# A change to a kernel

A Trainium2 kernel in Tile for eight cores. Each change is traced through the code before it is run; then its result is given, and at the end why.

## The inputs

From the reference program:

~~~python
D_MODEL = 1024
BATCH = 1
SEQ = 1024
DEPTH = 1
GRID_W = 64
CTX_LEN = 256
MIX_WIDTH = D_MODEL
POOL_WIDTH = MIX_WIDTH // 2
S5_WIDTH = MIX_WIDTH - POOL_WIDTH
POOL_WINDOWS = (2, 4, 8, 16)
N_POOL_GROUPS = len(POOL_WINDOWS)
POOL_CH = POOL_WIDTH // N_POOL_GROUPS
S5_GROUP = 16
S5_GROUPS = S5_WIDTH // S5_GROUP
S5_STATE = 64
D_FF = 2816
N_MOD = 9
EPS = 1e-6
DT_MIN = 1e-3
DT_MAX = 1e-1
kernel_name = "hybrid_pool_s5_macaron_dit_layer"
_drawn_inputs = setup_float32
def setup_float32(seed: int = 0) -> dict:
    key = jax.random.key(0)
    ks = jax.random.split(key, 24)
    f32 = jnp.float32
    D, F, G, P = D_MODEL, D_FF, S5_GROUPS, S5_STATE
    nrm = lambda k, shape, s: jax.random.normal(k, shape, f32) * s
    n_idx = jnp.arange(P, dtype=f32)
    log_dt = jax.random.uniform(ks[14], (DEPTH, 2, G), f32, math.log(DT_MIN), math.log(DT_MAX))
    return {
        "x": nrm(ks[0], (BATCH, SEQ, D), 1.0),
        "c": nrm(ks[1], (BATCH, D), 1.0),
        "ctx": nrm(ks[2], (BATCH, CTX_LEN, D), 1.0),
        "c_ctx": nrm(ks[3], (D,), 1.0),
        "norm_g": 1.0 + nrm(ks[4], (DEPTH, 3, D), 0.02),
        "w_ada": nrm(ks[5], (DEPTH, D, N_MOD * D), 0.5 * D ** -0.5),
        "b_ada": nrm(ks[6], (DEPTH, N_MOD * D), 0.01),
        "ffn_w1": nrm(ks[7], (DEPTH, 2, D, F), D ** -0.5),
        "ffn_w3": nrm(ks[8], (DEPTH, 2, D, F), D ** -0.5),
        "ffn_w2": nrm(ks[9], (DEPTH, 2, F, D), F ** -0.5),
        "w_in": nrm(ks[10], (DEPTH, D, MIX_WIDTH), D ** -0.5),
        "pool_w": nrm(ks[11], (DEPTH, N_POOL_GROUPS, POOL_CH, POOL_CH), POOL_CH ** -0.5),
        "pool_scale": 1.0 + nrm(ks[12], (DEPTH, POOL_WIDTH), 0.02),
        "s5_a_re": -0.5 + nrm(ks[13], (DEPTH, 2, G, P), 0.01),
        "s5_a_im": math.pi * n_idx + nrm(ks[15], (DEPTH, 2, G, P), 0.01),
        "s5_log_dt": log_dt,
        "s5_b_re": nrm(ks[16], (DEPTH, G, P, S5_GROUP), (2.0 * S5_GROUP) ** -0.5),
        "s5_b_im": nrm(ks[17], (DEPTH, G, P, S5_GROUP), (2.0 * S5_GROUP) ** -0.5),
        "s5_c_re": nrm(ks[18], (DEPTH, 2, G, S5_GROUP, P), (2.0 * P) ** -0.5),
        "s5_c_im": nrm(ks[19], (DEPTH, 2, G, S5_GROUP, P), (2.0 * P) ** -0.5),
        "s5_d": nrm(ks[20], (DEPTH, S5_WIDTH), 1.0),
        "s5_w_glu": nrm(ks[21], (DEPTH, S5_WIDTH, S5_WIDTH), S5_WIDTH ** -0.5),
        "w_out": nrm(ks[22], (DEPTH, MIX_WIDTH, D), MIX_WIDTH ** -0.5),
        "final_g": 1.0 + nrm(ks[23], (D,), 0.02),
    }
def setup_float32(seed=0):
    import zlib
    import numpy as np
    out = dict(_drawn_inputs(seed))
    spreads = {}
    factors = {'ctx': 64.0,
     'c_ctx': 64.0,
     'norm_g': 8.0,
     'b_ada': 5.814,
     'pool_scale': 70.92,
     's5_a_re': 64.0,
     's5_a_im': 51.872,
     's5_log_dt': 63.64,
     's5_b_re': 64.0,
     's5_b_im': 64.0,
     's5_c_re': 64.0,
     's5_c_im': 64.0,
     'final_g': 25.312,
     's5_d': 3.399,
     's5_w_glu': 4.553}
    for name, (base, spread) in spreads.items():
        noise = np.random.default_rng([zlib.crc32(name.encode()), seed]).standard_normal(out[name].shape)
        drawn = base * np.exp(spread * noise) if base else spread * noise
        out[name] = __import__('jax').numpy.asarray(drawn.astype(out[name].dtype))
    for name, factor in factors.items():
        out[name] = (out[name] * factor).astype(out[name].dtype)
    return out
def setup_inputs():
    return {k: jnp.asarray(v).astype(jnp.bfloat16) for k, v in setup_float32(0).items()}
~~~

## The kernel

This version passes the check below. Parts that the changes do not touch are left out, as marked.

~~~python
import math
import numpy as np
import ml_dtypes
from concourse import mybir
import concourse.bass as bass
from concourse.replica_groups import PhysicalAddress, get_dma_mask_from_physical, logical_to_physical_core_id
AF = mybir.ActivationFunctionType
ALU = mybir.AluOpType
AX = mybir.AxisListType
BF = mybir.dt.bfloat16
F32 = mybir.dt.float32
G = [list(range(8))]
ALL8 = ("core_a", "core_b", "hbm")
MAGIC = 12582912.0
TWO_PI = 6.283184
EPS = 1e-6
UP = [(0, 256), (256, 384), (640, 384), (1024, 384)]
DN = [(0, 2), (2, 3), (5, 3), (8, 3)]
def input_shard_spec():
    return {
        "x": (None, ALL8[:2], None),
        "ctx": (None, ALL8[:2], None),
# ... lines 23 to 37 left out
def _win(n, w):
    lo = w // 2
    hi = w - 1 - lo
    m = np.zeros((n, n))
    for t in range(n):
        a, b = max(t - lo, 0), min(t + hi + 1, n)
        m[t, a:b] = 1.0 / (b - a)
    return m
def _pool_table():
    t = np.zeros((4, 128, 192), np.float32)
    for k, w in enumerate((2, 4, 8, 16)):
        wr, wc = _win(16, w), _win(64, w)
        for p in range(128):
            for R in range(8):
                t[k, p, R * 16:R * 16 + 16] = wr[:, 2 * R + p // 64]
            t[k, p, 128:192] = wc[:, p % 64]
    return t.reshape(512, 192)
def _bc(ap, axis, n):
    ap = ap.unsqueeze(axis)
    shape = list(ap.shape)
    shape[axis] = n
    return ap.to_broadcast(shape)
def kernel(tc, ins, outs):
    nc = tc.nc
    out = outs[0]
    V, S, P, T = nc.vector, nc.scalar, nc.gpsimd, nc.tensor
    ET = mybir.EngineType
    def mask_to(src_phys, dst_phys):
        return get_dma_mask_from_physical(src_phys, dst_phys)
    def ppair(cc, out_ap, in_ap, sem):
        n = 0
        for arm in tc.SwitchCoreId([ET.Pool], n=128):
            me = arm.logical
            peer = me - me % 8 + ((me % 8) ^ 1)
            pp = logical_to_physical_core_id(peer, arm.node_id_4, trn_type="TRN2")
            pa = PhysicalAddress.from_phys(pp)
            mask = mask_to(arm.pa.phys, pp)
            n = bin(mask).count("1")
            cc.remote_dma(out_ap, in_ap, remote_sem=sem, pid=pa.pnc, routing_id=pa.rid, dma_engine_mask=mask)
        return n
    stream_no = [0]
    def stream():
        stream_no[0] += 1
        return "s%d" % stream_no[0]
    def pair_send(dst, src):
        with tc.collective(replica_groups=G, shared_outs=[dst], sems=1, stream=stream()) as cc:
            (recv,) = cc.sems
            n = ppair(cc, dst, src, recv)
            cc.wait_inc(recv, n, acquire=[dst])
    def all_gather(dst, src):
        with tc.collective(replica_groups=G, shared_outs=[dst], sems=1, stream=stream()) as cc:
            (recv,) = cc.sems
            cc.remote_dma_broadcast_einops(dst, src, remote_sem=recv, repeat="R p f -> S p R f")
            cc.wait_inc(recv, 16, acquire=[dst])
    def all_to_all(dst, src):
        with tc.collective(replica_groups=G, shared_outs=[dst], sems=1, stream=stream()) as cc:
            (recv,) = cc.sems
            cc.remote_dma_broadcast_einops(dst, src, remote_sem=recv, rearrange="R p S f -> S p R f")
            cc.wait_inc(recv, 16, acquire=[dst])
# ... lines 97 to 99 left out
    steps_d = nc.inline_tensor(np.tile(steps, (128, 1)), name="steps_c")
    with tc.sbuf_pool(name="sb", bufs=1) as sb, tc.psum_pool(name="ps", bufs=2) as ps, \
            tc.manual_schedule(engines={ET.PE, ET.Activation, ET.DVE, ET.SP}):
        def t_(shape, dt, name, tag=None):
            return sb.tile(shape, dt, name=name, tag=tag or name)
        cnt = [0]
        def p_(tag, shape=(128, 512), dt=F32):
            cnt[0] += 1
            return ps.tile(list(shape), dt, name="p%s%d" % (tag, cnt[0]), tag=tag)
        def act_set(n):
            S.preload_act_table_set(n)
        LNEXP, SILU, GELU = "natural_log_exp_and_others", "silu_and_others", "gelu_apprx_tanh_and_others"
        def rsqrt_(o, i, e=EPS, eng=V, after=None):
            a = eng.tensor_scalar(out=o, in0=i, scalar1=e, scalar2=None, op0=ALU.add)
            if after is not None:
                dep(a, after)
            return P.tensor_tensor(out=o, in0=o, in1=mhalf[:].to_broadcast(list(o.shape)), op=ALU.pow)
        def dep(a, b):
            tc.add_manual_dep(a.ins, b.ins.name, mybir.DependencyInfo(mybir.DependencyClass.Sync, mybir.DependencyReason.DATA), reason="pace")
        wq = []
        def ld(o, i, after=None, depth=2):
            d = nc.sync.dma_start(out=o, in_=i)
            if len(wq) >= depth:
                dep(d, wq[-depth])
            if after is not None:
                dep(d, after)
            wq.append(d)
        def rows(ap, o, n):
            return ap.rearrange("(k p) f -> p k f", p=128)[:, o:o + n, :]
        def cols(ap, o, n):
            return ap.rearrange("(k p) f -> p k f", p=128)[:, :, o:o + n]
        def w2_slice(w2p, m):
            for i, (o, n) in enumerate(DN[:len(w2p)]):
                if o <= m < o + n:
                    return w2p[i][:, m - o, :]
        act_set(SILU)
        ident = t_([128, 128], BF, "ident")
        vecs = t_([100, 128], BF, "vecs")
        vec2 = t_([68, 128], BF, "vec2")
# ... lines 139 to 149 left out
        wB = [t_([128, 8, n], BF, "w3a%d" % i, "wB%d" % i) for i, (o, n) in enumerate(UP)]
        w2a = [t_([128, n, 1024], BF, "w2a%d" % i, "wC%d" % i) for i, (o, n) in enumerate(DN)]
        pt = [t_([128, n, 1024], BF, "pt%d" % i, "wD%d" % i) for i, (o, n) in enumerate(DN[:3])]
        D = nc.sync.dma_start
        D(out=wada[:, 0:2048], in_=ins["w_ada"][0, :, 0:2048])
        D(out=ccol[:, 0:1], in_=ins["c"].rearrange("o p -> p o"))
        D(out=ccol[:, 1:2], in_=ins["c_ctx"].rearrange("(p o) -> p o", o=1))
        D(out=ident[:], in_=ident_d[:, :])
        pa_ = nc.scalar.partition_id()
        ja = pa_ % 2
        S.dma_start(out=x_own[:], in_=ins["x"][0, bass.ds(ja * 128, 128), :])
        S.dma_start(out=x_oth[:], in_=ins["x"][0, bass.ds((1 - ja) * 128, 128), :])
# ... lines 162 to 169 left out
        def vec2_loads():
            D(out=vec2[0:4, :], in_=ins["s5_a_re"][0].rearrange("d (q g) p -> (d q) (g p)", g=2))
            D(out=vec2[4:8, :], in_=ins["s5_a_im"][0].rearrange("d (q g) p -> (d q) (g p)", g=2))
            D(out=vec2[32:34, 0:32], in_=ins["s5_d"][0].rearrange("(a c) -> a c", a=2))
            D(out=vec2[64:68, 0:2], in_=ins["s5_log_dt"][0].rearrange("d (q g) -> (d q) g", g=2))
# ... lines 175 to 194 left out
        def warm(n):
            wm = p_("a")
            for i in range(n):
                T.matmul(wm[:], wz[:, 0:128], wz[:], start=True, stop=True)
        warm(7)
        V.memset(halfpi[:], math.pi / 2)
# ... lines 201 to 213 left out
        def ada_mm(pp, c0, n, lo=0):
            for i in range(lo, lo + n):
                T.matmul(pp[:, i, :], wada[:, (c0 + i) * 128:(c0 + i + 1) * 128], sc[:], start=True, stop=True)
        def ada_part(c0, n, nm, pp=None):
            if pp is None:
                pp = p_("c", (128, n, 2))
                ada_mm(pp, c0, n)
            part = t_([128, n * 2], F32, "part" + nm)
            parts.append(V.tensor_copy(part[:], pp[:].rearrange("p a b -> p (a b)")))
            every = t_([128, 8, n * 2], F32, "every" + nm)
            all_gather(every[:], part[:])
            def fin():
                red.append(V.tensor_reduce(out=mod[:, c0:c0 + n, :].rearrange("p a b -> p (a b)"), in_=every[:].rearrange("p r x -> p x r"), axis=AX.X, op=ALU.add))
                V.tensor_add(mod[:, c0:c0 + n, :], mod[:, c0:c0 + n, :], _bc(vt[:, c0:c0 + n], 2, 2))
            return fin
# ... lines 229 to 235 left out
        S.activation(out=junk[:], in_=x_own[:], func=AF.Square, scale=1.0 / 32, accum_out=ss[:, 0:1])
        V.scalar_tensor_tensor(out=junk2[:], in0=x_oth[:], scalar=1.0 / 1024, in1=x_oth[:], op0=ALU.mult, op1=ALU.mult, accum_out=ss[:, 1:2])
        S.activation(out=junk[0:64, :], in_=x_ctx[:], func=AF.Square, scale=1.0 / 32, accum_out=ss[0:64, 2:3])
        tr_own = p_("b", (128, 8, 128), BF)
        tr_ctx = p_("c", (128, 8, 32), BF)
        for k in range(8):
            T.transpose(tr_own[:, k, :], x_own[:, k * 128:(k + 1) * 128], ident[:])
        for k in range(8):
            T.transpose(tr_ctx[:, k, :], x_ctx[0:32, k * 128:(k + 1) * 128], ident[0:32, 0:32])
        warm(1)
        vt_ps = p_("d", (128, 100), BF)
        T.transpose(vt_ps[:], vecs[:], ident[0:100, 0:100])
        r0 = rsqrt_(rs[:, 0:1], ss[:, 0:1], eng=P)
        rsqrt_(rs[:, 1:3], ss[:, 1:3], eng=P, after=r0)
        V.tensor_copy(vt[:, 0:100], vt_ps[:])
        warm(3)
        fin1()
        xT = t_([128, 8, 160], F32, "xT")
        dgr = t_([128, 3, 128], BF, "dgr", "xn_own")
        for i in range(3):
            n = 64 if i == 2 else 128
            V.tensor_scalar(out=dgr[0:n, i, 0:n], in0=ident[0:n, 0:n], scalar1=rs[0:n, i:i + 1], scalar2=None, op0=ALU.mult)
        S.copy(xT[:, :, 0:128], tr_own[:])
        S.copy(xT[:, :, 128:160], tr_ctx[:])
        tpl = [p_(g, (128, 2, 2, 128)) for g in "ddbb"]
        tpc = [p_("c", (128, 4, 64)), p_("c", (128, 4, 64))]
        def lat(k):
            return tpl[k // 2][:, k % 2]
        def ctx(k):
            return tpc[k // 4][:, k % 4, :]
        KO = (0, 4, 1, 5, 2, 6, 3, 7)
        for i, xx in ((0, x_own), (1, x_oth)):
            for k in KO:
                T.matmul(lat(k)[:, i, :], xx[:, k * 128:(k + 1) * 128], dgr[:, i, :], start=True, stop=True)
        for k in KO:
            T.matmul(ctx(k), x_ctx[:, k * 128:(k + 1) * 128], dgr[0:64, 2, 0:64], start=True, stop=True)
        small = late_small()
        for i in range(1, 4):
# ... lines 274 to 277 left out
        for i in range(3):
            a = 2048 + 2304 * i
            b = 9216 if i == 2 else a + 2304
            ld(wada[:, a:b], ins["w_ada"][0, :, a:b])
        for i in range(4):
            ld(w2a[i][:], rows(ins["ffn_w2"][0, 0], *DN[i]))
        A1 = t_([128, 8, 2], F32, "A1")
        V.scalar_tensor_tensor(out=A1[:], in0=mod[:, 8:16, :], scalar=1.0, in1=_bc(vt[:, 72:80], 2, 2), op0=ALU.add, op1=ALU.mult)
        hT = t_([128, 8, 320], BF, "hT")
        for k in KO:
# ... lines 288 to 290 left out
            for o, i, x in ((lat_o, lat_i, 0), (ctx_o, ctx_i, 1)):
                if k > 3:
                    S.activation(out=o, in_=i, func=AF.Identity, scale=A1[:, k, x:x + 1], bias=mod[:, k, x:x + 1])
                else:
                    V.tensor_scalar(out=o, in0=i, scalar1=A1[:, k, x:x + 1], scalar2=mod[:, k, x:x + 1], op0=ALU.mult, op1=ALU.add)
        dep(P.memset(Xt[:], 0.0), red[0])
        BT = t_([128, 2, 2, 2, 4, 128], BF, "BT")
# ... lines 298 to 304 left out
        def xs_(ri, d, q, a, n):
            return Xt[:, ri, d, q, a:a + n].rearrange("p t g c -> p (t g c)")
        def ys_(ri, d, q, a, n):
            return Yt[:, ri, d, q, a:a + n].rearrange("p t g c -> p (t g c)")
        lastp = []
        def s5_tables():
# ... lines 311 to 316 left out
            v2_ps = p_("c", (128, 68), BF)
            T.transpose(v2_ps[:], vec2[:], ident[0:68, 0:68])
            V.tensor_copy(vt[:, 100:108], v2_ps[:, 0:8])
            V.tensor_copy(vt[:, 108:110], v2_ps[:, 32:34])
# ... lines 321 to 333 left out
            def frac(u, r):
                V.tensor_scalar(out=r, in0=u, scalar1=MAGIC, scalar2=MAGIC, op0=ALU.add, op1=ALU.subtract)
                V.tensor_sub(u, u, r)
            frac(un[:], rnd[:])
            def en_pow(n):
                V.tensor_tensor(out=en[:, :, n + 1:2 * n + 1], in0=en[:, :, 1:n + 1], in1=en[:, :, n:n + 1].to_broadcast([128, 4, n]), op=ALU.mult)
            phi = t_([128, 4], F32, "phi")
            V.tensor_scalar(out=phi[:], in0=un[:], scalar1=16.0, scalar2=None, op0=ALU.mult)
# ... lines 342 to 370 left out
            V.reciprocal(out=den[:], in_=den[:])
            V.tensor_scalar(out=nr[:], in0=pr[:, :, 1], scalar1=-1.0, scalar2=None, op0=ALU.add)
            ni = pi[:, :, 1]
            V.tensor_mul(cr[:], nr[:], ar)
# ... lines 375 to 394 left out
            def outer(dst, dst_ri, d, pw_r, pw_i, v_r, v_i, n, op):
                e = (dst_ri + 2 * d) % 2
                t1 = t_([128, 2, 17, 16], F32, "t1_%d%d%d" % (n, d, dst_ri), ("x_own", "t1b")[e])
                t2 = t_([128, 2, 17, 16], F32, "t2_%d%d%d" % (n, d, dst_ri), ("x_oth", "t2b")[e])
                V.tensor_tensor(out=t1[:, :, 0:n, :], in0=_bc(pw_r, 3, 16), in1=_bc(v_r, 2, n), op=ALU.mult)
                V.tensor_tensor(out=t2[:, :, 0:n, :], in0=_bc(pw_i, 3, 16), in1=_bc(v_i, 2, n), op=ALU.mult)
                for g, eng in ((1, P), (0, V)):
                    h = slice(64 * g, 64 * g + 64)
                    for q in range(2):
                        i = eng.tensor_tensor(out=dst[h, dst_ri, d, q, :, g, :], in0=t1[h, q, 0:n, :], in1=t2[h, q, 0:n, :], op=op)
                        if g:
                            lastp.append(i)
            for d in range(2):
                dd = slice(2 * d, 2 * d + 2)
                xr = pr[:, dd, 15::-1] if d == 0 else pr[:, dd, 0:16]
                xi = pi[:, dd, 15::-1] if d == 0 else pi[:, dd, 0:16]
                outer(Xt, 0, d, xr, xi, bb[:, 0, d], bb[:, 1, d], 16, ALU.subtract)
                yield
                outer(Xt, 1, d, xr, xi, bb[:, 1, d], bb[:, 0, d], 16, ALU.add)
                yield
            cT_ps = p_("c", (128, 128), BF)
            T.transpose(cT_ps[:], crow[:], ident[:])
            V.tensor_copy(cT[:].rearrange("p a b c d -> p (a b c d)"), cT_ps[:])
            V.tensor_scalar(out=cTn[:], in0=cT[:, 0], scalar1=-1.0, scalar2=None, op0=ALU.mult)
            cTi = t_([128, 2, 2, 16], F32, "cTi")
            V.tensor_scalar(out=cTi[:], in0=cT[:, 1], scalar1=-1.0, scalar2=None, op0=ALU.mult)
            V.tensor_copy(rc[:], cs[:, :, 17:97])
            V.tensor_copy(rsn[:, 0], sn[:, :, 17:97])
            V.tensor_scalar(out=rsn[:, 1], in0=sn[:, :, 17:97], scalar1=-1.0, scalar2=None, op0=ALU.mult)
            V.tensor_copy(coef[:], _bc(en[:, :, 16], 2, 80))
            V.memset(coef[:, :, 0:1], 0.0)
            for q in range(2):
                V.tensor_scalar(out=dg[:, q, :], in0=ident[:], scalar1=vt[:, 108 + q:109 + q], scalar2=None, op0=ALU.mult)
            yield
            for d in range(2):
                dd = slice(2 * d, 2 * d + 2)
                yr = pr[:, dd, 0:17] if d == 0 else pr[:, dd, 16::-1]
                yi = pi[:, dd, 0:17] if d == 0 else pi[:, dd, 16::-1]
                outer(Yt, 0, d, yr, yi, cT[:, 0, d], cT[:, 1, d], 17, ALU.subtract)
                yield
                outer(Yt, 1, d, yr, yi, cTi[:, d], cTn[:, d], 17, ALU.add)
                yield
        def s5_bt(d, q):
            bp = p_("c", (128, 8, 128), BF)
            for ri in range(2):
                for s in range(4):
                    T.transpose(bp[:, ri * 4 + s, :], Xt[:, ri, d, q, 4 * s:4 * s + 4].rearrange("p t g c -> p (t g c)"), ident[:])
            S.copy(BT[:, d, q].rearrange("p r s m -> p (r s) m"), bp[:])
        def s5_m(q):
            m0 = p_("d", (128, 4, 128))
            m1 = p_("d", (128, 4, 128))
            T.matmul(m0[:, 0, :], ident[:], dg[:, q, :], start=True, stop=False)
            for qq in range(4):
                for ri in range(2):
                    T.matmul(m0[32 * qq:32 * qq + 32, 0, 32 * qq:128], xs_(ri, 0, q, 15, 1), ys_(ri, 0, q, 0, 4 - qq), start=False, stop=False, tile_position=(0, 32 * qq))
                    T.matmul(m0[32 * qq:32 * qq + 32, 0, 0:32 * qq + 32], xs_(ri, 1, q, 0, 1), ys_(ri, 1, q, 16 - qq, qq + 1), start=False, stop=(ri == 1), tile_position=(0, 32 * qq))
            for d in range(1, 4):
                for ri in range(2):
                    T.matmul(m0[:, d, :], xs_(ri, 0, q, 12, 4), ys_(ri, 0, q, 4 * (d - 1) + 1, 4), start=(ri == 0), stop=(ri == 1))
                for ri in range(2):
                    T.matmul(m1[:, d - 1, :], xs_(ri, 1, q, 0, 4), ys_(ri, 1, q, 4 * (4 - d), 4), start=(ri == 0), stop=(ri == 1))
            V.tensor_copy(Mt[:, q, 0:4, :], m0[:])
            S.copy(Mt[:, q, 4:7, :], m1[:, 0:3, :])
        def pool_tables():
            for R in range(8):
                for h in range(2):
                    i = P.tensor_tensor(out=w2_slice(pt, R)[:, 512 * h:512 * h + 512].rearrange("p (r c) -> p r c", c=64),
                                        in0=_bc(ptab[:, R * 16 + 8 * h:R * 16 + 8 * h + 8], 2, 64), in1=_bc(ptab[:, 128:192], 1, 8), op=ALU.mult)
                    dep(i, lastp[-1])
        tabs = s5_tables()
        next(tabs)
        def up(w1p, w3p, rhs, n, act, cb=None, hold=None, KO=range(8)):
            first = [p_("a"), p_("a")]
            for kk, k in enumerate(KO):
                for m in range(2):
                    T.matmul(first[m][:, 0:n], w1p[0][:, k, m * 128:(m + 1) * 128], rhs[:, k, :], start=(kk == 0), stop=(kk == 7))
            for i, (o, wd) in enumerate(UP):
                for mm in range(wd // 128):
                    m = o // 128 + mm
                    p1 = p_("a") if m > 1 else first[m]
                    p3 = p_("bd"[m % 2] if m < 6 else "b")
                    for k in range(8 if m > 1 else 0):
                        T.matmul(p1[:, 0:n], w1p[i][:, k, mm * 128:(mm + 1) * 128], rhs[:, k, :], start=(k == 0), stop=(k == 7))
                    for k in range(8):
                        T.matmul(p3[:, 0:n], w3p[i][:, k, mm * 128:(mm + 1) * 128], rhs[:, k, :], start=(k == 0), stop=(k == 7))
                    sg = sb.tile([128, 320], BF, name="sg%d" % cnt[0], tag="sg%d" % (m % 2))
                    S.activation(out=sg[:, 0:n], in_=p1[:, 0:n], func=AF.Silu)
                    mi = V.tensor_mul(act[:, m, :], sg[:, 0:n], p3[:, 0:n])
                    if hold is not None:
                        hold.append(mi)
                    if cb:
                        cb(m)
        fin2, pp2 = [], []
        def cb(m):
            next(tabs, 1)
            if m in (7, 8):
                s5_bt(0, m - 7)
            if m in (9, 10):
                s5_bt(1, m - 9)
            if m == 6:
                pp2.append(p_("d", (128, 56, 2)))
            if 6 <= m < 9:
                ada_mm(pp2[0], 16, (18, 18, 20)[m - 6], 18 * (m - 6))
            if m == 8:
                fin2.append(ada_part(16, 56, "2", pp2[0]))
        act1 = t_([128, 11, 320], BF, "act1", "act")
        up(wA, wB, hT[:], 320, act1[:], cb, None, KO)
        for _ in tabs:
            pass
        pool_tables()
        act_set(LNEXP)
        wout = [t_([128, n, 1024], BF, "wout%d" % i, "wB%d" % i) for i, (o, n) in enumerate(DN[:3])]
        wglu = t_([128, 4, 512], BF, "wglu", "wB3")
        w3b = [t_([128, 8, n], BF, "w3b%d" % i, "wA%d" % i) for i, (o, n) in enumerate(UP)]
        poolw = t_([128, 4, 128], BF, "poolw")
        win = t_([128, 8, 1024], BF, "win", "wada")
        for o, n in DN[:3]:
            ld(win[:, o:o + n, :], rows(ins["w_in"][0], o, n))
        ld(poolw[:], ins["pool_w"][0].rearrange("k c d -> c k d"))
        fg4 = t_([128, 256], BF, "fg4")
        for h in range(4):
            D(out=fg4[32 * h:32 * h + 32, :], in_=ins["final_g"][256 * h:256 * h + 256].partition_broadcast(32))
        for i in range(2):
            ld(wout[i][:], rows(ins["w_out"][0], *DN[i]))
        GR = [(0, 3), (3, 3), (6, 2)]
        snd = t_([128, 8, 160], BF, "snd")
        rcv = t_([128, 8, 160], BF, "rcv")
        A2 = t_([128, 8, 2], F32, "A2")
        A3 = t_([128, 8], F32, "A3")
        g1 = t_([128, 8, 2], F32, "g1")
        g3 = t_([128, 8], F32, "g3")
        xs = t_([128, 8, 162], BF, "xs")
        xa2 = t_([128, 8, 129], BF, "xa2", "xn_oth")
        gb = t_([128, 16], BF, "gb")
        gbc = t_([128, 1024], BF, "gbc")
        g5bc = t_([128, 1024], BF, "g5bc", "junk2")
        for gi, (o, n) in enumerate(GR):
            pd = p_("c", (128, 3, 160))
            for dc in range(n):
                for m in range(11):
                    T.matmul(pd[:, dc, :], w2_slice(w2a, m)[:, (o + dc) * 128:(o + dc + 1) * 128], act1[:, m, 160:320], start=(m == 0), stop=(m == 10))
            S.copy(snd[:, o:o + n, :], pd[:, 0:n, :])
            if gi == 0:
                fin2[0]()
                V.tensor_scalar(out=g1[:], in0=mod[:, 16:24, :], scalar1=0.5, scalar2=None, op0=ALU.mult)
                V.scalar_tensor_tensor(out=A2[:], in0=mod[:, 32:40, :], scalar=1.0, in1=_bc(vt[:, 80:88], 2, 2), op0=ALU.add, op1=ALU.mult)
                V.scalar_tensor_tensor(out=A3[:], in0=mod[:, 56:64, 0], scalar=1.0, in1=vt[:, 88:96], op0=ALU.add, op1=ALU.mult)
                V.tensor_scalar(out=g3[:], in0=mod[:, 64:72, 0], scalar1=0.5, scalar2=None, op0=ALU.mult)
                V.tensor_copy(xs[:, :, 160:162], mod[:, 24:32, :])
                V.tensor_copy(xa2[:, :, 128], mod[:, 48:56, 0])
                V.tensor_copy(gb[:, 0:8], mod[:, 40:48, 0])
                V.tensor_copy(gb[:, 8:16], g3[:])
            if gi == 0:
                pair_send(rcv[:, 0:3, :], snd[:, 0:3, :])
            elif gi == 2:
                pair_send(rcv[:, 3:8, :], snd[:, 3:8, :])
        x1 = t_([128, 8, 160], F32, "x1", "hT")
        sq = t_([128, 8, 160], BF, "sq")
        wi = [p_("a", (128, 3, 162)), p_("a", (128, 3, 162)), p_("b", (128, 3, 162))]
        sp = p_("b", (128, 160))
        def w_in_step(k):
            for sl in range(8):
                o = wi[sl // 3]
                T.matmul(o[0:64, sl % 3, :], win[:, k, 512 + sl * 64:512 + sl * 64 + 64], xs[:, k, :], start=(k == 0 and sl % 3 == 0), stop=(k == 7 and sl in (2, 5, 7)), tile_position=(0, 0))
                T.matmul(o[64:128, sl % 3, :], win[:, k, sl * 64:sl * 64 + 64], xs[:, k, :], start=(k == 0 and sl % 3 == 0), stop=(k == 7 and sl in (2, 5, 7)), tile_position=(0, 64))
        LC = ((0, 128, 0), (128, 160, 1))
        def late_loads(i0):
            ld(wout[2][:], rows(ins["w_out"][0], *DN[2]), i0)
            ld(wglu[:], ins["s5_w_glu"][0].rearrange("(k p) f -> p k f", p=128))
            for i in range(4):
                ld(w3b[i][:], cols(ins["ffn_w3"][0, 1], *UP[i]))
        for k in range(8):
            pd = p_("cd"[k % 2], (128, 160))
            for m in range(11):
                T.matmul(pd[:], w2_slice(w2a, m)[:, k * 128:(k + 1) * 128], act1[:, m, 0:160], start=(m == 0), stop=False)
            T.matmul(pd[:], ident[:], rcv[:, k, :], start=False, stop=True)
            if k < 4:
                gp = p_("dc"[k % 2])
                for j in range(4):
                    T.matmul(gp[:, 128 * j:128 * j + 128], gb[:, 4 * k + j:4 * k + j + 1].to_broadcast([128, 128]), ident[:], start=(j == 0), stop=(j == 3))
            for a, b, x in LC:
                i = V.scalar_tensor_tensor(out=x1[:, k, a:b], in0=pd[:, a:b], scalar=g1[:, k, x:x + 1], in1=xT[:, k, a:b], op0=ALU.mult, op1=ALU.add)
            for a, b, x in LC:
                S.activation(out=xs[:, k, a:b], in_=x1[:, k, a:b], func=AF.Copy, scale=A2[:, k, x:x + 1])
            S.activation(out=sq[:, k, :], in_=x1[:, k, :], func=AF.Square)
            if k < 4:
                S.copy((g5bc, gbc)[k // 2][:, 512 * (k % 2):512 * (k % 2) + 512], gp[:])
            if k == 0:
                late_loads(i)
            if k in (4, 5, 6):
                for r in (2 * k - 8, 2 * k - 7):
                    V.tensor_mul(w2_slice(wout, r), w2_slice(wout, r), g5bc[:])
            if k >= 1:
                w_in_step(k - 1)
        for k in range(8):
            T.matmul(sp[:], ones[:], sq[:, k, :], start=(k == 0), stop=(k == 7))
        w_in_step(7)
        w1b = [t_([128, 8, n], BF, "w1b%d" % i, "wC%d" % i) for i, (o, n) in enumerate(UP)]
        rbc = t_([128, 162], F32, "rbc")
        V.memset(rbc[:, 160:162], 1.0)
        S.activation(out=rbc[:, 0:160], in_=sp[:], func=AF.Ln, bias=eps[:])
        S.activation(out=rbc[:, 0:160], in_=rbc[:, 0:160], func=AF.Exp, scale=-0.5)
        act_set(GELU)
        pay = t_([128, 8, 162], BF, "pay", "snd")
        for i, (o, n) in enumerate(GR):
            V.tensor_tensor(out=pay[:, o:o + n, :], in0=wi[i][:, 0:n, :], in1=_bc(rbc[:], 1, n), op=ALU.mult)
        rx = t_([128, 8, 162], BF, "rx", "every2")
        all_to_all(rx[:], pay[:])
        s5_m(0)
        for k in (6, 7):
            V.tensor_mul(w2_slice(wout, k), w2_slice(wout, k), g5bc[:])
        s5_m(1)
        nid = t_([128, 128], BF, "nid")
        V.tensor_scalar(out=nid[:], in0=ident[:], scalar1=-1.0, scalar2=None, op0=ALU.mult)
        idh = t_([128, 128], BF, "idh")
        V.tensor_scalar(out=idh[:], in0=ident[:], scalar1=0.5, scalar2=None, op0=ALU.mult)
        mixb = t_([128, 3328], BF, "mixb", "act")
        u4 = mixb[:, 0:768].rearrange("p (a b) -> p a b", a=2)
        prx = mixb[:, 768:1280].rearrange("p (a b) -> p a b", a=8)
        ry_t = mixb[:, 1280:1792].rearrange("p (a b) -> p a b", a=8)
        yz = mixb[:, 1792:2816].rearrange("p (a b) -> p a b", a=8)
        st = mixb[:, 2816:3328].rearrange("p (r a b) -> p r a b", r=2, a=4)
        ub = t_([128, 2, 2], F32, "ub")
        ups = [p_("a"), p_("a")]
        for q in range(2):
            for qq in range(4):
                upm = T.matmul(ups[q][32 * qq:32 * qq + 32, 0:320], ident[0:64, q * 32:q * 32 + 32], rx[0:64, :, qq:160:4], start=True, stop=True, tile_position=(0, 32 * qq))
            for qq in range(4):
                T.matmul(ups[q][32 * qq:32 * qq + 32, 320:322], ident[0:64, q * 32:q * 32 + 32], rx[0:64, 0, 160:162], start=True, stop=True, tile_position=(0, 32 * qq))
        ubc = [V.tensor_copy(ub[:, q, :], ups[q][:, 320:322]) for q in range(2)]
        for q in range(2):
            uv = ups[q][:, 0:320].rearrange("p (r m) -> p r m", m=40)
            if q == 0:
                V.tensor_scalar(out=u4[:, q, 64:320].rearrange("p (r m) -> p r m", m=32), in0=uv[:, :, 0:32], scalar1=ub[:, q, 0:1], scalar2=None, op0=ALU.add)
            else:
                S.activation(out=u4[:, q, 64:320].rearrange("p (r m) -> p r m", m=32), in_=uv[:, :, 0:32], func=AF.Identity, bias=ub[:, q, 0:1])
            V.tensor_scalar(out=u4[:, q, 0:64].rearrange("p (r m) -> p r m", m=8), in0=uv[:, :, 32:40], scalar1=ub[:, q, 1:2], scalar2=None, op0=ALU.add)
        for q in range(2):
            S.copy(u4[:, q, 320:384], u4[:, q, 0:64])
        for i in range(2):
            ld(w1b[i][:], cols(ins["ffn_w1"][0, 1], *UP[i]), upm)
        hp_ps = p_("c", (128, 8, 64))
        for R in range(8):
            T.matmul(hp_ps[:, R, :], rx[:, R, 0:128], ident[:, 64:128], start=True, stop=True)
        def keep(n, tag):
            wm = p_(tag)
            for i in range(n):
                T.matmul(wm[:, 0:256], ident[:], fg4[:], start=True, stop=True)
        keep(6, "c")
        hp = t_([128, 8, 64], BF, "hp", "every1")
        S.copy(hp[:], hp_ps[:])
        x1b = t_([128, 8, 128], BF, "x1b", "xT")
        ws = [p_("bd"[d], (128, 2, 2, 80)) for d in range(2)]
        for d in range(2):
            for ri in range(2):
                for q in range(2):
                    for s in range(4):
                        rhs = u4[:, q, s:320:4] if d == 0 else u4[:, q, 380 + s:60 + s:-4]
                        T.matmul(ws[d][:, ri, q, :], BT[:, d, q, ri, s, :], rhs, start=(s == 0), stop=(s == 3))
        wsb = t_([128, 2, 2, 80], F32, "wsb", "rcv")
        S.copy(wsb[:], ws[1][:])
        S.copy(x1b[:], x1[:, :, 0:128])
        po = p_("c", (128, 8, 64))
        for r in range(8):
            for R in range(8):
                T.matmul(po[:, r, :], w2_slice(pt, R)[:, r * 128:(r + 1) * 128], hp[:, R, :], start=(R == 0), stop=False)
            T.matmul(po[:, r, :], nid[:], hp[:, r, :], start=False, stop=True)
        w2b = [t_([128, n, 1024], BF, "w2b%d" % i, "wD%d" % i) for i, (o, n) in enumerate(DN)]
        ppay = t_([128, 8, 64], BF, "ppay", "xs")
        S.copy(ppay[:], po[:])
        all_to_all(prx, ppay[:])
        y = [p_("a", (128, 256)), p_("a", (128, 256))]
        for q in range(2):
            ul = u4[:, q, 64:320].rearrange("p (k s) -> p k s", s=4)
            yv = y[q][:].rearrange("p (k s) -> p k s", s=4)
            T.matmul(y[q][:], Mt[:, q, 0, :], u4[:, q, 64:320], start=True, stop=False)
            for d in range(1, 4):
                T.matmul(yv[:, :, d:4], Mt[:, q, d, :], ul[:, :, 0:4 - d], start=False, stop=False)
                T.matmul(yv[:, :, 0:4 - d], Mt[:, q, 3 + d, :], ul[:, :, d:4], start=False, stop=False)
        w_ = slice(15, 79)
        for d in range(2):
            dd = slice(2 * d, 2 * d + 2)
            w = ws[d]
            pa1, pb1, g, h = [t_([128, 2, 2, 80], F32, "sc%d%d" % (i, d), tg) for i, tg in enumerate((("x_own", "x_oth", "t1b", "t2b"), ("junk2", "xn_own", "junk", "snd"))[d])]
            cf = coef[:, dd, :].rearrange("p a b -> p (a b)")
            cc_ = _bc(rc[:, dd, :], 1, 2)
            R_ = (V, P)[d]
            if d:
                w = wsb
            R_.tensor_mul(pa1[:], w[:], cc_)
            R_.tensor_mul(pb1[:], w[:, 1::-1], rsn[:, :, dd, :])
            R_.tensor_add(g[:], pa1[:], pb1[:])
            for ri in range(2):
                V.tensor_tensor_scan(out=h[:, ri].rearrange("p a b -> p (a b)"), data0=cf, data1=g[:, ri].rearrange("p a b -> p (a b)"), initial=0.0, op0=ALU.mult, op1=ALU.add)
            V.tensor_mul(pa1[:, :, :, 0:64], h[:, :, :, w_], cc_[:, :, :, w_])
            V.tensor_mul(pb1[:, :, :, 0:64], h[:, 1::-1, :, w_], rsn[:, 1::-1, dd, w_])
            V.tensor_add(st[:, :, dd], pa1[:, :, :, 0:64], pb1[:, :, :, 0:64])
        yg = t_([128, 8, 2, 32], BF, "yg", "x_ctx")
        late = t_([128, 3, 512], BF, "late", "BT")
        dT, yh, th = [late[:, i].rearrange("p (j t) -> p j t", j=4) for i in (0, 1, 2)]
        def readout(d):
            for q in range(2):
                for s in range(4):
                    for ri in range(2):
                        lhs = ys_(ri, d, q, 4 * s + (1 if d == 0 else 0), 4)
                        rhs = st[:, ri, q, :] if d == 0 else st[:, ri, 2 + q, 63::-1]
                        T.matmul(y[q][:, s:256:4], lhs, rhs, start=False, stop=(s == 3 and d == 1 and ri == 1))
        readout(0)
        mix = [p_("c", (128, 2, 128)), p_("d", (128, 2, 128)), p_("c", (128, 2, 128)), p_("d", (128, 2, 128))]
        def wo(k, dc):
            return w2_slice(wout, k)[:, dc * 128:(dc + 1) * 128]
        for dc in range(8):
            T.matmul(mix[dc // 2][:, dc % 2, :], ident[:], x1b[:, dc, :], start=(dc % 2 == 0), stop=False)
        keep(7, "b")
        readout(1)
        for q in range(2):
            S.activation(out=yg[:, :, q, :], in_=y[q][:].rearrange("p (s m) -> p s m", m=32), func=AF.Gelu_apprx_tanh)
        ry = ry_t.rearrange("p r (a m) -> p r a m", a=2)
        all_to_all(ry_t, yg[:].rearrange("p r a m -> p r (a m)"))
        dt_ps = p_("b", (128, 4, 128), BF)
        for k in range(4):
            T.transpose(dt_ps[:, k, :], prx[:, 2 * k:2 * k + 2, :].rearrange("p a b -> p (a b)"), ident[:])
        S.copy(dT, dt_ps[:])
        keep(5, "b")
        yp_ps = p_("b", (128, 4, 128))
        for k in range(4):
            T.matmul(yp_ps[:, k, :], poolw[:, k, :], dT[:, k, :], start=True, stop=True)
        for k in range(4):
            V.tensor_scalar(out=yz[:, k, :], in0=yp_ps[:, k, :], scalar1=vt[:, 96 + k:97 + k], scalar2=None, op0=ALU.mult)
        def mixk(ks):
            for dc in range(8):
                for k in ks:
                    T.matmul(mix[dc // 2][:, dc % 2, :], wo(k, dc), yz[:, k, :], start=False, stop=False)
        keep(4, "b")
        mixk((0, 1))
        yh_ps = [p_("a", (128, 2, 128)), p_("a", (128, 2, 128))]
        ryv = ry.rearrange("p (j r) a m -> p r a j m", r=2)
        for jh in range(2):
            for qq in range(4):
                for r2 in range(2):
                    for q in range(2):
                        b0 = (r2 * 2 + q) * 32
                        T.matmul(yh_ps[jh][b0:b0 + 32, :, qq:128:4], idh[:, 32 * qq:32 * qq + 32], ryv[:, r2, q, 2 * jh:2 * jh + 2], start=True, stop=True, tile_position=(0, b0))
        mixk((2,))
        V.tensor_copy(yh[:, 0:2], yh_ps[0][:])
        yhc = S.copy(yh[:, 2:4], yh_ps[1][:])
        for i in range(2, 4):
            ld(w1b[i][:], cols(ins["ffn_w1"][0, 1], *UP[i]), yhc)
        gl = [p_("b", (128, 2, 128)), p_("b", (128, 2, 128))]
        for j in range(4):
            for k in range(4):
                T.matmul(gl[j // 2][:, j % 2, :], wglu[:, k, j * 128:(j + 1) * 128], yh[:, k, :], start=(k == 0), stop=(k == 3))
            if j % 2:
                jj2 = slice(j - 1, j + 1)
                S.activation(out=th[:, jj2], in_=gl[j // 2][:], func=AF.Tanh)
                V.scalar_tensor_tensor(out=yz[:, 4 + j - 1:4 + j + 1, :], in0=th[:, jj2], scalar=1.0, in1=yh[:, jj2], op0=ALU.add, op1=ALU.mult)
        mixk((3,))
        mixk((4, 5))
        act_set(LNEXP)
        x2b = t_([128, 8, 128], BF, "x2b", "xn_own")
        for dc in range(8):
            for k in (6, 7):
                T.matmul(mix[dc // 2][:, dc % 2, :], wo(k, dc), yz[:, k, :], start=False, stop=(k == 7 and dc % 2 == 1))
            if dc % 2:
                i = dc // 2
                for k in (dc - 1, dc):
                    if i % 2:
                        S.activation(out=xa2[:, k, 0:128], in_=mix[i][:, k % 2, :], func=AF.Copy, scale=A3[:, k:k + 1])
                    else:
                        V.tensor_scalar(out=xa2[:, k, 0:128], in0=mix[i][:, k % 2, :], scalar1=A3[:, k:k + 1], scalar2=None, op0=ALU.mult)
        for i in range(4):
            if i % 2:
                S.activation(out=sq[:, 2 * i:2 * i + 2, 0:128], in_=mix[i][:], func=AF.Square)
            else:
                V.tensor_copy(x2b[:, 2 * i:2 * i + 2, :], mix[i][:])
                V.tensor_mul(sq[:, 2 * i:2 * i + 2, 0:128], x2b[:, 2 * i:2 * i + 2, :], x2b[:, 2 * i:2 * i + 2, :])
        rb2 = t_([128, 129], F32, "rb2")
        rbo = t_([128, 129], F32, "rbo")
        V.memset(rb2[:, 128:129], 1.0)
        xa2o = t_([128, 8, 129], BF, "xa2o", "xn_ctx")
        def rstd2():
            sp2 = p_("a", (128, 128))
            for k in range(8):
                T.matmul(sp2[:], ones[:], sq[:, k, 0:128], start=(k == 0), stop=(k == 7))
            S.activation(out=rb2[:, 0:128], in_=sp2[:], func=AF.Ln, bias=eps[:])
            S.activation(out=rb2[:, 0:128], in_=rb2[:, 0:128], func=AF.Exp, scale=-0.5)
            act_set(SILU)
            for i in (1, 3):
                V.tensor_copy(x2b[:, 2 * i:2 * i + 2, :], mix[i][:])
            with tc.collective(replica_groups=G, shared_outs=[xa2o[:], rbo[:]], sems=2, stream=stream()) as cc:
                sa, sbm = cc.sems
                n = ppair(cc, xa2o[:], xa2[:], sa)
                cc.wait_inc(sa, n, acquire=[xa2o[:]])
                n = ppair(cc, rbo[:], rb2[:], sbm)
                cc.wait_inc(sbm, n, acquire=[rbo[:]])
        fin = t_([128, 8, 1024], BF, "fin", "wada")
        act2 = t_([128, 2, 11, 128], BF, "act2", "act")
        xb = t_([128, 2048], F32, "xb", "BT")
        xtail = t_([128, 1024], F32, "xtail", "Xt")
        hold = []
        pend = []
        def up2(rhs, rb, act, mid=None, cb=None):
            for i, (o, wd) in enumerate(UP):
                for mm in range(wd // 128):
                    m = o // 128 + mm
                    p1 = p_("ac"[m % 2])
                    p3 = p_("bd"[m % 2])
                    for k in range(8):
                        T.matmul(p1[:, 0:129], w1b[i][:, k, mm * 128:(mm + 1) * 128], rhs[:, k, :], start=(k == 0), stop=(k == 7))
                    for k in range(8):
                        T.matmul(p3[:, 0:129], w3b[i][:, k, mm * 128:(mm + 1) * 128], rhs[:, k, :], start=(k == 0), stop=(k == 7))
                    if m == 0 and mid:
                        mid()
                    sg = sb.tile([128, 128], BF, name="sg%d" % cnt[0], tag="sgb%d" % (m % 3))
                    at = xb[:, 258 * (m % 3):258 * (m % 3) + 129]
                    ut = xb[:, 258 * (m % 3) + 129:258 * (m % 3) + 258]
                    V.tensor_mul(at, p1[:, 0:129], rb)
                    S.activation(out=sg[:, 0:128], in_=at[:, 0:128], func=AF.Silu, bias=at[:, 128:129])
                    V.tensor_mul(ut, p3[:, 0:129], rb)
                    while pend:
                        pend.pop()()
                    def fin_m(m=m, ut=ut, sg=sg):
                        hold.append(V.scalar_tensor_tensor(out=act[:, m, :], in0=ut[:, 0:128], scalar=ut[:, 128:129], in1=sg[:, 0:128], op0=ALU.add, op1=ALU.mult))
                        if cb:
                            cb(m)
                    pend.append(fin_m)
        def cb3(m):
            if m == 0:
                for i in (9, 10):
                    P.tensor_mul(w2_slice(w2b, i), w2_slice(w2b, i), gbc[:])
            if m == 1:
                P.memset(fin[:], 0.0)
            if m in (1, 3, 5, 7):
                r = 5 + m // 2
                V.tensor_mul(w2_slice(w2b, r), w2_slice(w2b, r), gbc[:])
        def cb2(m):
            if m == 0:
                for i in range(4):
                    ld(w2b[i][:], rows(ins["ffn_w2"][0, 1], *DN[i]), hold[0])
                for i in range(5):
                    P.tensor_mul(w2_slice(w2b, i), w2_slice(w2b, i), gbc[:])
        up2(xa2[:], rb2[:], act2[:, 0], rstd2, cb2)
        up2(xa2o[:], rbo[:], act2[:, 1], None, cb3)
        pend.pop()()
        act_set(LNEXP)
        snd2 = t_([128, 1024], BF, "snd2", "x_oth")
        rcv2 = t_([128, 1024], BF, "rcv2", "x_ctx")
        o_t = t_([128, 1024], BF, "o_t", "x_own")
        fold = t_([128, 128], F32, "fold", "t1b")
        for i in range(4):
            r = slice(32 * i, 32 * i + 32)
            V.tensor_copy(fold[r, :].rearrange("p (j c) -> p j c", j=4), _bc(ident[r, r], 1, 4))
        s3 = t_([128, 4], F32, "s3")
        ms = t_([128, 4], F32, "ms")
# ... lines 849 to 852 left out
        def bl(b):
            return slice(256 * b, 256 * b + 256)
        def down(pd, act, b, stop, ms_):
            for m in ms_:
                for h in range(4):
                    T.matmul(pd[32 * h:32 * h + 32, 0:256], act[:, m, 32 * b:32 * b + 32], w2_slice(w2b, m)[:, 256 * h:256 * h + 256], start=(m == 0), stop=(stop and m == 10), tile_position=(0, 32 * h))
        def oth_a(b):
            pq_[b] = p_("c")
            down(pq_[b], oth, b, True, range(6))
        def oth_b(b):
            down(pq_[b], oth, b, True, range(6, 11))
            V.tensor_copy(snd2[:, bl(b)], pq_[b][:, 0:256])
            pair_send(rcv2[:, bl(b)], snd2[:, bl(b)])
        def own_a(b):
            down(po_[b], own, b, False, range(6))
        def own_b(b):
            pd = po_[b]
            down(pd, own, b, False, range(6, 11))
            for k in range(2):
                for h in range(4):
                    T.matmul(pd[32 * h:32 * h + 32, 128 * k:128 * k + 128], x2b[:, 2 * h + k, 32 * b:32 * b + 32], ident[:], start=False, stop=False, tile_position=(0, 32 * h))
            T.matmul(pd[:, 0:256], ident[:], rcv2[:, bl(b)], start=False, stop=True)
            S.activation(out=jk2[:, bl(b)], in_=pd[:, 0:256], func=AF.Square, scale=1.0 / 32, accum_out=s3[:, b:b + 1])
            V.tensor_mul(xtail[:, bl(b)], pd[:, 0:256], fg4[:])
        def norm(b):
            pf = p_("a")
            T.matmul(pf[:, 0:1], fold[:], s3[:, b:b + 1], start=True, stop=True)
            S.activation(out=ms[:, b:b + 1], in_=pf[:, 0:1], func=AF.Ln, bias=eps[:])
            S.activation(out=ms[:, b:b + 1], in_=ms[:, b:b + 1], func=AF.Exp, scale=-0.5)
# ... lines 882 to 906 left out
~~~

## The check

Each version is built for the chip and then run in the instruction-level simulator with its race detector on. The run must end, and the outputs must be finite and agree with the reference within bounds. A version can fail by a data race, a semaphore race, a deadlock, NaN or inf, wrong values, a read of memory that it has not written, or a refusal by the build. The simulator fills memory that was never written with NaN and refuses most reads of bytes that still belong to an earlier tile. Tile gives a tile its slot at its first write; tiles of one tag take their slots in the order in which the code first writes them, while other ready work may be reordered; a deadlock over slots is found when the kernel is built. The race detector takes semaphore waits and drains, with what follows from them, as order. Queue order serves between TensorE's matmuls and transposes, except in the row-tile case below; on another engine it does not order a compute instruction's write after an earlier compute instruction's read, whatever the distance. It also counts as data races, when nothing orders them, two engines on one PSUM bank and 32-partition quadrant, reads included; two matmuls from different row tiles of one tiling mode into one bank and quadrant; and two Pool instructions in which different Q7 cores both read or both write the same 16 partitions, the cores being counted from each operand's start partition. A wait on an engine's compute instruction covers its earlier compute instructions. Most reads of SBUF or PSUM bytes last written under another tensor's name are refused, padding included.

## Change 1, to the kernel above

~~~diff
--- before.py
+++ after.py
@@ -552,6 +552,9 @@
         sq = t_([128, 8, 160], BF, "sq")
         wi = [p_("a", (128, 3, 162)), p_("a", (128, 3, 162)), p_("b", (128, 3, 162))]
         sp = p_("b", (128, 160))
+        def gate_row(gp, k):
+            for j in range(4):
+                T.matmul(gp[:, 128 * j:128 * j + 128], gb[:, 4 * k + j:4 * k + j + 1].to_broadcast([128, 128]), ident[:], start=(j == 0), stop=(j == 3))
         def w_in_step(k):
             for sl in range(8):
                 o = wi[sl // 3]
@@ -566,19 +569,22 @@
         for k in range(8):
             pd = p_("cd"[k % 2], (128, 160))
             for m in range(11):
-                T.matmul(pd[:], w2_slice(w2a, m)[:, k * 128:(k + 1) * 128], act1[:, m, 0:160], start=(m == 0), stop=False)
-            T.matmul(pd[:], ident[:], rcv[:, k, :], start=False, stop=True)
-            if k < 4:
+                T.matmul(pd[:], w2_slice(w2a, m)[:, k * 128:(k + 1) * 128], act1[:, m, 0:160], start=(m == 0), stop=(m == 10 and k > 2))
+            if k < 3:
+                T.matmul(pd[:], ident[:], rcv[:, k, :], start=False, stop=True)
+            else:
+                for a, b, x in LC:
+                    P.scalar_tensor_tensor(out=xT[:, k, a:b], in0=rcv[:, k, a:b], scalar=g1[:, k, x:x + 1], in1=xT[:, k, a:b], op0=ALU.mult, op1=ALU.add)
+            if k < 2:
                 gp = p_("dc"[k % 2])
-                for j in range(4):
-                    T.matmul(gp[:, 128 * j:128 * j + 128], gb[:, 4 * k + j:4 * k + j + 1].to_broadcast([128, 128]), ident[:], start=(j == 0), stop=(j == 3))
+                gate_row(gp, k)
             for a, b, x in LC:
                 i = V.scalar_tensor_tensor(out=x1[:, k, a:b], in0=pd[:, a:b], scalar=g1[:, k, x:x + 1], in1=xT[:, k, a:b], op0=ALU.mult, op1=ALU.add)
             for a, b, x in LC:
                 S.activation(out=xs[:, k, a:b], in_=x1[:, k, a:b], func=AF.Copy, scale=A2[:, k, x:x + 1])
             S.activation(out=sq[:, k, :], in_=x1[:, k, :], func=AF.Square)
-            if k < 4:
-                S.copy((g5bc, gbc)[k // 2][:, 512 * (k % 2):512 * (k % 2) + 512], gp[:])
+            if k < 2:
+                S.copy(g5bc[:, 512 * k:512 * k + 512], gp[:])
             if k == 0:
                 late_loads(i)
             if k in (4, 5, 6):
@@ -705,7 +711,10 @@
             return w2_slice(wout, k)[:, dc * 128:(dc + 1) * 128]
         for dc in range(8):
             T.matmul(mix[dc // 2][:, dc % 2, :], ident[:], x1b[:, dc, :], start=(dc % 2 == 0), stop=False)
-        keep(7, "b")
+        for k in range(2):
+            gp = p_("b")
+            gate_row(gp, 2 + k)
+            S.copy(gbc[:, 512 * k:512 * k + 512], gp[:])
         readout(1)
         for q in range(2):
             S.activation(out=yg[:, :, q, :], in_=y[q][:].rearrange("p (s m) -> p s m", m=32), func=AF.Gelu_apprx_tanh)
~~~

### Trace

1. The diff, hunk by hunk.
 - Hunk 1 adds `gate_row(gp, k)`: four matmuls from `gb[:, 4k+j]` and `ident` into one PSUM tile `gp`, the body of the old inline loop.
 - Hunk 2a changes the `pd` group (tags c, d): `stop` falls on m == 10 for k > 2. The identity matmul over `rcv[:, k, :]` remains for k < 3. For k = 3..7, two Pool instructions per k update `xT[:, k, a:b]` in place from `rcv`, `g1` and `xT`.
 - Hunk 2b limits the inline gate rows to k = 0, 1 (tags d, c), copied to `g5bc`.
 - Hunk 3 replaces `keep(7, "b")` by two tiles of tag b, filled by `gate_row(gp, 2 + k)` and copied by ScalarE to the halves of `gbc`.

2. Accumulation flags of `pd`, by hand. k = 0: m = 0 starts, m = 10 has `stop=False`, and the identity matmul stops. k = 2 is the same, since `k > 2` is false. k = 3: m = 0 starts, m = 10 stops, and no identity matmul follows. k = 7 is the same. Every group has one start and one stop. Each `pd` is 160 fp32 columns, 640 bytes of one bank, with no second group in that tile.

3. Do the values agree? The old x1 is (pd + rcv)·g1 + xT. For k ≥ 3 the new path makes xT' = rcv·g1 + xT and then pd·g1 + xT'. `LC` gives (0,128,0) and (128,160,1), so the latent and context columns use `g1[:, k, 0]` and `g1[:, k, 1]` in both instructions. Only fp32 rounding order differs, and `xT` is F32. For k < 3, `xT` is untouched and rcv enters through PE. Each k gets rcv exactly once.

4. Who writes the operands of the Pool instructions? `xT` is written by `S.copy(xT[:, :, 0:128], tr_own[:])` and by the copy for 128:160, over all eight k. `g1` comes from VectorE in the gi == 0 block. `rcv[:, 3:8, :]` comes from the gi == 2 `pair_send`, whose `cc.wait_inc(recv, n, acquire=[dst])` acquires that slice. Indices 3..7 lie exactly inside it. All are written under their own names before the Pool reads in program order, and Tile tracks these dependencies across engines.

5. Can VectorE read `xT` too early? Its instruction for k reads `xT[:, k, a:b]`, which Pool wrote just before in program order. That is a read after write between two engines on one tile, so a semaphore is generated. The rebinding of `i` is also safe: the Pool loop does not assign it, and `late_loads(i)` runs at k == 0 with the VectorE instruction.

6. Pool against Pool. All operands start at partition 0 and span 128 partitions, so core c serves 16c..16c+15 in every one of these instructions. The column ranges are disjoint between the two instructions of a k and between different k. In-place use has `out` and `in1` with the same access pattern. No operand is in PSUM. The cross-core hazard has nothing to act on here.

7. Is the instruction legal on Pool? The operands are bf16 and fp32 in SBUF with a [128, 1] fp32 scalar, all starting in quadrant 0. Printed Pool code already uses `tensor_tensor`, `tensor_scalar` (through `rsqrt_(..., eng=P)`), `tensor_mul` and `memset`, but every printed `scalar_tensor_tensor` before the change is on VectorE. The Trainium skill does not say whether Pool accepts this opcode. The stated GpSimd prohibition, PSUM, does not bite. This point remains a build risk, not a finding.

8. Does Pool's place in the schedule make a cycle? Pool is absent from `manual_schedule`'s set, so its ready work may be reordered. The ten new instructions need the second pair_send, `g1` and `xT`. The send needs `snd[:, 3:8, :]`, whose copies precede the k loop on ScalarE. VectorE for k = 3 waits for Pool, and PE can then stall in `w_in_step(3)`, which reads `xs[:, 3, :]`. Nothing the Pool instructions need lies behind that stall. The later `all_to_all(rx[:], pay[:])` depends on them through x1, xs and wi. No cycle appears.

9. Slot reuse after the new readers. `x1b` takes tag `xT`, and `wsb` takes tag `rcv`. Their slots are released after all accessors of the earlier tile, which now include Pool. `x1b` is written by ScalarE after x1 is complete, and x1 depends on the Pool results anyway. The removed PE reads of `rcv` leave no other consumer relying on that wait: x1 waits through Pool.

10. Gate rows and `gb`. Inline k = 0, 1 take gb columns 0..7 into `g5bc` halves 0 and 512, as `(g5bc, gbc)[k // 2]` did. Hunk 3 passes 2 and 3, taking columns 8..15, the `g3` values from `V.tensor_copy(gb[:, 8:16], g3[:])`. In each tile j = 0 starts, and j = 1..3 find cleared bits and overwrite disjoint 128-column ranges; 512 fp32 fill 2 KiB. The Trainium skill's PSUM page gives this idiom for groups sharing a bank.

11. Is `gbc` read before the new copy? The first printed readers are in `cb2` and `cb3`, `P.tensor_mul(w2_slice(w2b, i), ..., gbc[:])`, well after. The `wout` scaling at k = 4, 5, 6 and later 6, 7 uses `g5bc` only, complete after k = 1. Both halves of `gbc` are written, so no NaN remains.

12. Tag b with two slots. `ws[0]` holds one; the other was `wi[2]` or `sp`, both finished by the time of `pay`. The first new gp takes that free slot. The second needs `ws[0]` released, whose readers are the d = 0 VectorE multiplications (`R_ = V`). They precede the scan that feeds `readout(0)`, already ahead of it on PE. Next, `dt_ps` needs the first gp's slot after its ScalarE copy. That copy sits before the Gelu in ScalarE order, and it waits only on gate matmuls ahead of `readout(1)` on PE. It closes without a cycle.

13. Bank conflicts. The ScalarE copy of gp 0 and PE's writes of gp 1 use different slots, hence different banks; reuse by `dt_ps` waits for the release. `mix` occupies both slots of c and both of d and is not touched. In the k loop, tags c and d lose the k = 2, 3 gp tiles, which only eases the rotation.

14. Weighing: dataflow, flags, slots and Pool partitions close. The riskiest new access is Pool's in-place `xT` update between the remote arrival in `rcv` and VectorE's read; `acquire=[dst]` and the tracked read after write close it. The one remaining doubt is build acceptance of `scalar_tensor_tensor` on Pool. The forecast is a pass, with a refusal by the build as the chief alternative.

Verdict before the run: it passes the check (chance of passing: 62 in 100).

### Result

The version was refused by the build.

~~~text
ValueError: I-1369: Engine Pool is invalid for TensorScalarPtr instruction. Must be DVE. A scalar_tensor_tensor runs only on the Vector engine (DVE), and the compiler refuses the program. Use nc.vector.scalar_tensor_tensor
~~~

## Trying a fix

Step 7 named this as a doubt. I-1369 rejects `P.scalar_tensor_tensor`, added for k = 3..7; no other printed line puts that form on Pool. The repair keeps Pool and fp32 through a broadcast `tensor_tensor` product, which `rsqrt_` already prints on Pool, then an add; `x1[:, k]` holds the product without new space.

~~~diff
--- before.py
+++ after.py
@@ -575,5 +575,6 @@
             else:
                 for a, b, x in LC:
-                    P.scalar_tensor_tensor(out=xT[:, k, a:b], in0=rcv[:, k, a:b], scalar=g1[:, k, x:x + 1], in1=xT[:, k, a:b], op0=ALU.mult, op1=ALU.add)
+                    P.tensor_tensor(out=x1[:, k, a:b], in0=rcv[:, k, a:b], in1=g1[:, k, x:x + 1].to_broadcast([128, b - a]), op=ALU.mult)
+                    P.tensor_tensor(out=xT[:, k, a:b], in0=xT[:, k, a:b], in1=x1[:, k, a:b], op=ALU.add)
             if k < 2:
                 gp = p_("dc"[k % 2])
~~~

Only `tensor_tensor` remains for this update on Pool, and its broadcast operand has printed precedents. `x1[:, k]` is fp32 and VectorE overwrites it only after Pool's add, on which its read of `xT` waits. All operands start at partition 0, so each core reads its own partitions. No tile is added. What remains is a second fault hidden by the refusal, such as the two gate tiles of tag b or the arrival in `rcv`; a pass is likelier. Chance of passing: 77 in 100.

The patched version passed the check.

The run confirms that the refusal is gone and that the whole change passes; it was not run on a chip. The patch cures the fault and keeps the update on Pool, but ten instructions become twenty. In `rsqrt_` the broadcast `tensor_tensor` has `op=ALU.pow`; a broadcast product on Pool stands in `pool_tables`. The message's own `nc.vector.scalar_tensor_tensor` is another mend, giving up Pool's share.

## Why change 1 failed

This refusal goes by opcode and engine, not by the operands or the order. The rule that decides the case comes from the message; the skill's GpSimd page bars operands in PSUM, and these lie in SBUF. What protected the lines before the change is that each printed `scalar_tensor_tensor` was issued from `V`, while `rcv` entered `pd` through TensorE.

On a chip. The build refuses this version, so no program exists and nothing reaches a chip.

The trace in hindsight. Step 7 is where the trace went wrong. It asked the right question and noted that "every printed `scalar_tensor_tensor` before the change is on VectorE", then left it as "a build risk, not a finding"; step 14 weighed it below a pass. Pool's other opcodes, `tensor_tensor`, `tensor_scalar`, `tensor_mul` and `memset`, gave no support to this one.

The printed code held a hint, not a proof. In `rsqrt_` the work goes to Pool through `tensor_scalar` and `tensor_tensor`, and `outer` gives Pool plain `tensor_tensor`; the patched version builds the update from that opcode. With the engine rule known, the added line alone decides the case. Steps 2, 3 and 10 hold against the code, and the patched version keeps what they cover, with the update split into a product and an add.

To carry over. When a change puts an instruction on an engine that ran no such opcode before, check that opcode on that engine, not just the operands; `scalar_tensor_tensor` is refused on Pool and must be issued on the Vector engine, or be split into opcodes that Pool accepts.
